# A change to a kernel

A Trainium2 kernel in Tile. Each change is traced through the code before it is run; then its result is given, and at the end why.

## The inputs

From the reference program:

~~~python
D_MODEL = 2048
BATCH = 1
SEQ = 512
DEPTH = 1
MIX_WIDTH = D_MODEL
SSM_WIDTH = D_MODEL // 2
CONV_WIDTH = MIX_WIDTH - SSM_WIDTH
SSM_CH_PER_GROUP = 16
SSM_GROUPS = SSM_WIDTH // SSM_CH_PER_GROUP
SSM_STATE = 64
IN_WIDTH = SSM_WIDTH + 2 * CONV_WIDTH
CONV_K = 31
N_EXPERT_GROUPS = 4
EXPERTS_PER_GROUP = 8
N_EXPERTS = N_EXPERT_GROUPS * EXPERTS_PER_GROUP
EXPERT_TOP_K = 2
EXPERT_HIDDEN = D_MODEL // 8
PLE_DIM = 256
DEEPNORM_ALPHA = (2 * DEPTH) ** 0.25
DEEPNORM_BETA = (8 * DEPTH) ** -0.25
LN_EPS = 1e-5
LAMBDA_RE_MAX = -1e-4
DT_MIN = 1e-3
DT_MAX = 1e-1
kernel_name = 'hymba_s5_conformer_hmoe_deepnorm'
_first_inputs = setup_inputs
_narrow_inputs = setup_inputs
~~~

The reference program's inputs, by name, type and shape:

~~~text
x: float32 [1, 512, 2048]
p: float32 [1, 1, 512, 256]
w_in: float32 [1, 2048, 3072]
b_in: float32 [1, 3072]
lam_re: float32 [1, 64, 64]
lam_im: float32 [1, 64, 64]
log_dt: float32 [1, 64]
ssm_b_re: float32 [1, 64, 64, 16]
ssm_b_im: float32 [1, 64, 64, 16]
ssm_c_re: float32 [1, 64, 16, 64]
ssm_c_im: float32 [1, 64, 16, 64]
ssm_d: float32 [1, 1024]
w_glu: float32 [1, 1024, 1024]
b_glu: float32 [1, 1024]
w_dw: float32 [1, 31, 1024]
b_dw: float32 [1, 1024]
conv_ln_g: float32 [1, 1024]
conv_ln_b: float32 [1, 1024]
w_o: float32 [1, 2048, 2048]
b_o: float32 [1, 2048]
ln1_g: float32 [1, 2048]
ln1_b: float32 [1, 2048]
w_rg: float32 [1, 2048, 4]
b_rg: float32 [1, 4]
w_re: float32 [1, 2048, 32]
b_re: float32 [1, 32]
w_gate: float32 [1, 32, 2048, 256]
w_up: float32 [1, 32, 2048, 256]
w_down: float32 [1, 32, 256, 2048]
ln2_g: float32 [1, 2048]
ln2_b: float32 [1, 2048]
w_p: float32 [1, 256, 2048]
w_pg: float32 [1, 2048, 2048]
b_pg: float32 [1, 2048]
ln3_g: float32 [1, 2048]
ln3_b: float32 [1, 2048]
~~~

## The kernel

This version passes the check below. Parts that the changes do not touch are left out, as marked.

~~~python
import math
from contextlib import ExitStack
import concourse.bass as bass
import concourse.tile as tile
from concourse import mybir
from concourse.masks import make_identity
FT = mybir.dt.float32
FR = mybir.dt.float32r
I32 = mybir.dt.int32
AF = mybir.ActivationFunctionType
OP = mybir.AluOpType
AX = mybir.AxisListType
PSUM = bass.MemoryType.PSUM
DRAM = bass.MemoryType.DRAM
P = 128
D = 2048
S = 512
KD = D // P
NB = 8
NN = S // NB
NG = 64
CH = 16
GT = 8
NT = S // P
NE = 32
FH = 256
ALPHA = 2.0 ** 0.25
EPS = 1e-5
# ... lines 29 to 37 left out
GROUPS = [(30, 31), (0,), (3, 14, 23, 28), (2, 17, 25), (1, 24, 27), (5, 13, 15, 29), (6, 11, 16, 26), (7, 12, 18, 20),
          (8, 9, 19, 22), (4, 10, 21)]
NGR = len(GROUPS)
NM = max(len(g) for g in GROUPS)
NP = NM * NGR
NRING = 16
NSV = 2 * NT * (1 + 2 * NGR + NP)
def build(tc, I, out, dbg=None, stages=9):
    nc = tc.nc
    V = nc.vector
    A = nc.scalar
    G = nc.gpsimd
    T = nc.tensor
    dbg = dbg or {}
    top = ExitStack()
    cpool = top.enter_context(tc.tile_pool(reuse_waits="tile", name="cpool", bufs=1))
    rpool = top.enter_context(tc.tile_pool(reuse_waits="tile", name="rpool", bufs=1))
    dpool = top.enter_context(tc.tile_pool(reuse_waits="tile", name="dpool", bufs=1, space=DRAM))
    def dump(name, ap, sel=None):
        if name in dbg:
            nc.sync.dma_start(dbg[name] if sel is None else sel(dbg[name]), ap)
    turn = [0]
    def raw_load(src):
        t = rpool.tile([P, 2048], FT, name="raw", tag="raw", bufs=2)
        nc.sync.dma_start(t, src)
        return t
    def split(hi, lo, src, eng=V):
        A.copy(hi, src)
        eng.tensor_tensor(lo, src, hi.bitcast(FT), op=OP.subtract)
    def hsplit(pool, src, bufs, eng=V):
        hi = pool.tile([P, 1024], FR, name="whi", tag="whi", bufs=bufs)
        lo = pool.tile([P, 1024], FR, name="wlo", tag="wlo", bufs=bufs)
        split(hi, lo, src, eng)
        return hi, lo
    def wsplit(pool, raw, bufs, engs=(V, V)):
        return [hsplit(pool, raw[:, 1024 * q:1024 * q + 1024], bufs, engs[q]) for q in range(2)]
    def ahead(makers, n):
        made, left = [], list(makers)
        while left or made:
            while left and len(made) < (n if isinstance(n, int) else n[0]):
                made.append(left.pop(0)())
            yield made.pop(0)
    def mm3(ps, lh, ll, rh, rl, start, stop):
        T.matmul(ps, lh, rh, start=start, stop=False)
        T.matmul(ps, lh, rl, start=False, stop=False)
        T.matmul(ps, ll, rh, start=False, stop=stop)
# ... lines 84 to 91 left out
        def tile(self, shape, dtype=FT, name=None, bufs=1):
            n = 1
            for d in shape[1:]:
                n *= d
            v = self.t[:, self.n:self.n + n]
            self.n += n
            if dtype != FT:
                v = v.bitcast(dtype)
            if len(shape) == 3:
                v = v.rearrange("p (a b) -> p a b", b=shape[2])
            elif len(shape) == 4:
                v = v.rearrange("p (a b c) -> p a b c", b=shape[2], c=shape[3])
            elif len(shape) == 5:
                v = v.rearrange("p (a b c d) -> p a b c d", b=shape[2], c=shape[3], d=shape[4])
            return v
    def exp_parts(pool, x, shape, tag):
        def w(nm, dt=FT):
            return pool.tile(shape, dt, name=f"{tag}{nm}")
# ... lines 110 to 112 left out
        V.tensor_scalar(k, xc, LOG2E, MAGIC, op0=OP.mult, op1=OP.add)
# ... lines 114 to 118 left out
            V.scalar_tensor_tensor(h, h, cf, r, op0=OP.add, op1=OP.mult)
        V.tensor_scalar(k2, k, 127.0, 8388608.0, op0=OP.add, op1=OP.mult)
        V.tensor_copy(s, k2)
        return h, s.bitcast(FT)
# ... lines 123 to 131 stand in the diff
        V.tensor_scalar(f, f, -0.5, 1597463007.0, op0=OP.mult, op1=OP.add)
        V.tensor_copy(y, f)
# ... lines 134 to 140 stand in the diff
        mv = pool.tile([P, 2], FT, name="lnmv", tag=f"{tag}mv", bufs=2)
        V.bn_aggr(mv, stats)
        return mv[:, 0:1], rsqrt(pool, mv[:, 1:2], tag)
    def layer_norm(dst, t, mean, rstd, gain, bias):
        V.scalar_tensor_tensor(t, t, mean, gain, op0=OP.subtract, op1=OP.mult)
        V.scalar_tensor_tensor(dst, t, rstd, bias, op0=OP.mult, op1=OP.add)
    def row(pool, name, tag=None):
        t = pool.tile([P, D], FT, name=name, tag=tag or name)
        A.dma_start(t, I[name].broadcast_to([P, D]))
        return t
    def list_parts(sv):
        o = 2 * NT * (1 + 2 * NGR)
        return (sv[:, 2 * NT:o].rearrange("p (n a i) -> p n a i", n=2 * NT, a=2),
                sv[:, o:].rearrange("p (n e) -> p n e", n=2 * NT))
    def slot_lists(dst, dstw, hot, z, iof, sv, lp, lw):
        val, vw = list_parts(sv)
        V.tensor_tensor(hot, iof.unsqueeze(1).broadcast_to([P, 2 * NT, P]),
                        sv[:, 0:2 * NT].unsqueeze(2).broadcast_to([P, 2 * NT, P]), op=OP.is_equal)
        for n in range(2 * NT):
            T.matmul(lp[:, 0:2 * NGR], hot[:, n], val[:, n].rearrange("p a i -> p (a i)"), start=n == 0, stop=n == 2 * NT - 1)
        V.tensor_scalar(z, lp[:, 0:2 * NGR], 0.0, 1.0e6, op0=OP.is_equal, op1=OP.mult)
        V.scalar_tensor_tensor(z, lp[:, 0:2 * NGR], -1.0, z, op0=OP.add, op1=OP.add)
        V.tensor_copy(dst, z)
        for n in range(2 * NT):
            T.matmul(lw[:, 0:NP], hot[:, n], vw[:, n], start=n == 0, stop=n == 2 * NT - 1)
        V.tensor_copy(dstw, lw[:, 0:NP])
    ident = cpool.tile([P, P], FT, name="ident")
    make_identity(nc, ident)
    h_dram = dpool.tile([S, D], FT, name="h_dram")
    p_dram = dpool.tile([NT, 4, P, 512], FT, name="p_dram")
    y_dram = [dpool.tile([2 * S, D // 2], FT, name=f"y_dram{c}") for c in range(2)]
    s12 = cpool.tile([P, 72], FT, name="s12")
    tab = cpool.tile([P, NP + NGR + 1], I32, name="tab")
    sv_dram = dpool.tile([P, NSV], FT, name="sv_dram")
    ov_dram = dpool.tile([P, 7, (2 + NM) * NGR], I32, name="ov_dram")
    sl0 = cpool.tile([P, 2 * NGR], I32, name="sl0")
# ... lines 177 to 182 stand in the diff
    def conv_taps(ct, acc=None):
        spill = acc is None
        if spill:
            acc = cvp.tile([P, S], FT, name="acc", bufs=2)
        hc = hcs[ct]
        V.tensor_scalar(acc, hc[:, 0:S], wdw[:, ct, 0:1], bdw[:, ct:ct + 1], op0=OP.mult, op1=OP.add)
        for k in range(1, 31):
# ... lines 190 to 203 stand in the diff
                r = raw_load(I["xT"][c])
# ... lines 205 to 213 stand in the diff
            b_in = cvp.tile([P, 24], FT, name="b_in")
            A.dma_start(b_in, I["b_in"])
            dsk = tpool.tile([P, 8], FT, name="dsk")
            A.dma_start(dsk, I["ssm_d"])
            wdw = cvp.tile([P, 8, 31], FT, name="wdw")
            A.dma_start(wdw, I["w_dw"])
            bdw = cvp.tile([P, 8], FT, name="bdw")
            A.dma_start(bdw, I["b_dw"])
            sig = tpool.tile([P, 1], FT, name="sig")
            V.memset(sig[0:64], 1.0)
            V.memset(sig[64:128], -1.0)
            one = tpool.tile([P, 1], FT, name="one")
            V.memset(one, 1.0)
            hpi = tpool.tile([P, 1], FT, name="hpi")
            V.memset(hpi, math.pi / 2)
            setup = ExitStack()
            spool = setup.enter_context(tc.tile_pool(reuse_waits="tile", name="spool", bufs=1))
# ... lines 231 to 266 left out
            cs = spool.tile([P, 7, NG], FT, name="cs")
# ... lines 268 to 303 left out
            for n, b in ((1, 1), (2, 2), (4, 4)):
# ... lines 305 to 311 left out
                V.tensor_tensor(hr, hr, t4, op=OP.subtract)
# ... lines 313 to 316 left out
            Cb = tpool.tile([P, 8, 4, 6], FT, name="Cb")
            Sb = tpool.tile([P, 8, 4, 6], FT, name="Sb")
            for dst, srct in ((Cb, cs), (Sb, sn)):
                for hf in range(2):
                    ph = slice(64 * hf, 64 * hf + 64)
# ... lines 322 to 328 stand in the diff
                gs = slice(g0, g0 + GT)
                ba, bb, ca, cb = (vpool.tile([P, GT, CH], FT, name=n, bufs=1) for n in ("ba", "bb", "ca", "cb"))
                for t, a, b in ((ba, "ssm_b_re", "ssm_b_im"), (bb, "ssm_b_im", "ssm_b_re"),
                                (ca, "ssm_c_re", "ssm_c_im"), (cb, "ssm_c_im", "ssm_c_re")):
                    A.dma_start(t[0:64], I[a][:, gs])
                    A.dma_start(t[64:128], I[b][:, gs])
                E.tensor_scalar(ca, ca, sig, None, op0=OP.mult)
                E.tensor_scalar(cb, cb, sig, None, op0=OP.mult)
                bw = tpool.tile([P, GT, 2 * CH], FT, name="bw")
                sm = tpool.tile([P, GT, CH], FT, name="sm")
                qrb = qr[:, 0, gs].unsqueeze(2).broadcast_to([P, GT, CH])
                qib = qi[:, 0, gs].unsqueeze(2).broadcast_to([P, GT, CH])
# ... lines 341 to 347 left out
                def table(dst, x, y, ts):
                    sh = [P, GT, CH, NB]
# ... lines 350 to 384 left out
                cc = tpool.tile([P, 4, NN], FT, name="cc")
# ... lines 386 to 413 left out
            def ssm_tile(ft, u, tabs):
# ... lines 415 to 419 left out
                xp = bank("xp")
# ... lines 421 to 424 left out
                def scan():
# ... lines 426 to 439 left out
                    yp = bank("yp")
# ... lines 441 to 448 left out
                def activate(yp):
                    yb = vpool.tile([P, GT, NN], FT, name="yb", tag="xr", bufs=1)
                    A.copy(flat(yb), yp)
                    yd = dpool.tile([GT, P, NN], FT, name=f"yd{ft}")
                    A.dma_start(yd.rearrange("g q n -> q g n"), yb)
                    yc = vpool.tile([P, S], FT, name="yc", bufs=1)
                    A.dma_start(yc, yd.rearrange("g (h i) n -> (g h) (i n)", i=NB))
                    V.scalar_tensor_tensor(yc, u, dsk[:, ft:ft + 1], yc, op0=OP.mult, op1=OP.add)
                    dump("yssm", yc, lambda d: d[ft])
                    gl = vpool.tile([P, S], FT, name="gl", tag="xs", bufs=2)
                    A.activation(gl, yc, AF.Square)
                    A.activation(gl, gl, AF.Identity, scale=0.044715, bias=one)
                    V.tensor_tensor(gl, gl, yc, op=OP.mult)
                    A.activation(gl, gl, AF.Sigmoid, scale=GELU)
                    V.tensor_tensor(gl, yc, gl, op=OP.mult)
# ... lines 464 to 470 stand in the diff
                V.scalar_tensor_tensor(hc[:, 30:].rearrange("p (n i) -> p i n", i=NB),
                                       pv.rearrange("p (i n) -> p i n", i=NB), b_in[:, 8 + ct:9 + ct],
                                       sg.rearrange("p (i n) -> p i n", i=NB), op0=OP.add, op1=OP.mult)
                return hc
            slot = [0]
            waiting = []
            def later(n, fns):
                waiting.extend((slot[0] + n, fn) for fn in fns)
            def w_in_mm(hl):
                ps = bank("zp", 4)
                for k in range(KD):
                    wh, wl = hl[k // 8]
                    sl = slice(k % 8 * P, (k % 8 + 1) * P)
                    mm3(ps, wh[:, sl], wl[:, sl], xh[:, k], xl[:, k], k == 0, k == KD - 1)
                    if waiting and waiting[0][0] <= slot[0]:
                        waiting.pop(0)[1]()
                return ps
            gates = {}
# ... lines 489 to 494 stand in the diff
                    tabs[0] = ssm_tables(0)
                if kind == 0:
                    u = vpool.tile([P, S], FT, name="u", bufs=3)
                    A.activation(u, ps, AF.Identity, bias=b_in[:, j:j + 1])
                    ssm_tile(j, u, tabs.pop(j))
                    if j < 7:
                        tabs[j + 1] = ssm_tables(j + 1)
                elif kind == 1:
                    gates[j] = ps
                else:
# ... lines 505 to 513 stand in the diff
        yhl = [[y2.tile([P, KD, 2 * P], FR, name=f"y{a}{g}") for a in "hl"] for g in range(2)]
# ... lines 515 to 595 stand in the diff
            wrv = r[:, 0:576].rearrange("p (k e) -> p k e", k=KD)
# ... lines 597 to 642 stand in the diff
                nc.sync.dma_start(tt[m], I["x_tok"][m])
            st1 = [op_.tile([P, 4, 6], FT, name=f"st{m}") for m in range(NT)]
            wr = op_.tile([P, KD, 36], FT, name="wr")
            A.dma_start(wr, I["w_r"])
            lg = op_.tile([P, NT, 36], FT, name="lg")
            wts = op_.tile([P, 2, NT], FT, name="wts")
            l1T = op_.tile([P, 32], FT, name="l1T")
            A.dma_start(l1T, I["ln1_T"])
            G.tensor_tensor(wr, wr, l1T[:, 0:KD].unsqueeze(2).broadcast_to([P, KD, 36]), op=OP.mult)
            lacc = [op_.tile([P, 36], FT, name=f"la{m}") for m in range(NT)]
            g1 = row(op_, "ln1_g")
            b1 = row(op_, "ln1_b")
            ones = op_.tile([P, P], FT, name="ones")
            G.memset(ones, 1.0)
            iof = op_.tile([P, P], FT, name="iof")
            tri = op_.tile([P, P], FT, name="tri")
            ibx = op_.tile([P, 512], FT, name="boc", bufs=2)
            iot = ibx[:, 0:P].bitcast(I32)
            iop = op_.tile([P, NT], I32, name="iop")
            tokv = op_.tile([P, 2, NT, 2], FT, name="tokv")
            ecol = op_.tile([P, 1], FT, name="ecol")
            kb = op_.tile([P, NE], FT, name="kb")
            kbc = op_.tile([NE, 1], FT, name="kbc")
            G.iota(iot, pattern=[[1, P]], base=0, channel_multiplier=-1)
            G.tensor_copy(tri, iot)
            G.tensor_scalar(tri, tri, 0.0, None, op0=OP.is_gt)
            G.iota(iot, pattern=[[1, P]], base=0, channel_multiplier=0)
            G.tensor_copy(iof, iot)
            G.iota(iop, pattern=[[P, NT]], base=1, channel_multiplier=1)
            for j in range(2):
                G.tensor_copy(tokv[:, j, :, 0], iop)
                G.tensor_scalar(tokv[:, j, :, 1], tokv[:, j, :, 0], 2.0, float(j - 1), op0=OP.mult, op1=OP.add)
            G.tensor_scalar(ecol, tokv[:, 0, 0:1, 0], -1.0, None, op0=OP.add)
            G.tensor_scalar(kb, iof[:, 0:NE], -1.0, None, op0=OP.mult)
            G.memset(kb[:, 0:1], -1.0e5)
            G.memset(kb[:, NE - 1:NE], -2.0e5)
            kd_ = ibx[0:NE, P:P + NE]
            G.tensor_tensor(kd_, kb[0:NE], ident[0:NE, 0:NE], op=OP.mult)
# ... lines 681 to 692 stand in the diff
                    V.tensor_copy(lacc[m], lp[:, 0:36])
                else:
                    V.tensor_tensor(lacc[m], lacc[m], lp[:, 0:36], op=OP.add)
            def finish(m):
                mean, rstd = ln_stats(op_, st1[m], "s")
                nm = op_.tile([P, 1], FT, name="nm", bufs=2)
                V.scalar_tensor_tensor(nm, mean, -1.0, rstd, op0=OP.mult, op1=OP.mult)
                lt = op_.tile([P, 36], FT, name="lt", bufs=2)
                V.scalar_tensor_tensor(lt, s12[:, 0:36], nm, s12[:, 36:72], op0=OP.mult, op1=OP.add)
                V.scalar_tensor_tensor(lg[:, m], lacc[m], rstd, lt, op0=OP.mult, op1=OP.add)
                for q in range(4):
                    i = slice(q * 512, (q + 1) * 512)
                    t = tt[m][:, i]
                    if m < NT - 1:
                        layer_norm(t, t, mean, rstd, g1[:, i], b1[:, i])
                    else:
                        A.activation(t, t, AF.Identity, scale=rstd, bias=nm)
                        G.tensor_tensor(t, t, g1[:, i], op=OP.mult)
                        G.tensor_tensor(t, t, b1[:, i], op=OP.add)
                A.dma_start(h_dram[m * P:(m + 1) * P], tt[m])
                dump("h", tt[m], lambda d: d[m * P:(m + 1) * P])
            for c in range(4):
                cs_ = slice(c * 512, (c + 1) * 512)
                boc = op_.tile([P, 512], FT, name="boc", bufs=2)
                A.dma_start(boc, I["b_o"][:, cs_].broadcast_to([P, 512]))
# ... lines 718 to 724 stand in the diff
                    logits(m, c)
                if c < 3:
                    for q in range(0 if c else 2, 4):
                        hl = next(w_o)
                        for m in range(NT):
                            o_mm(ps[m], m, q, hl)
                    for m in range(NT):
                        evac(m)
                else:
                    hls = [next(w_o) for q in range(4)]
                    for m in range(NT):
                        for q in range(4):
                            o_mm(ps[m], m, q, hls[q])
# ... lines 738 to 740 left out
            rp1 = Carve(op_.tile([P, D], FT, name="rsc1", tag="tt1"))
# ... lines 742 to 756 left out
            def first_max(mx, x, n, tag, oh=None):
# ... lines 758 to 761 left out
                V.tensor_tensor(oh, oh, mn.unsqueeze(2).broadcast_to([P, NT, n]), op=OP.is_equal)
# ... lines 763 to 766 left out
            V.tensor_tensor(em.rearrange("p t (g e) -> p t g e", g=4), el.rearrange("p t (g e) -> p t g e", g=4),
                            pen.unsqueeze(3).broadcast_to([P, NT, 4, 8]), op=OP.add)
            v0, v1 = rt("v0", NT), rt("v1", NT)
            V.tensor_reduce(v0, em, axis=AX.X, op=OP.max)
            oo = rt("oo", 2, NT, NE)
            oh0 = first_max(v0, em, NE, "a", oo[:, 0])
            V.scalar_tensor_tensor(em, oh0, -2.0 * BIG, em, op0=OP.mult, op1=OP.add)
            V.tensor_reduce(v1, em, axis=AX.X, op=OP.max)
# ... lines 775 to 786 stand in the diff
            rkv = rk[:, 0:NT * NE].rearrange("p (t e) -> p t e", t=NT)
            E32 = slice(0, NE)
            ccol, kcol, rcol, krow = rt("ccol", 1)[E32], rt("kcol", 1)[E32], rt("rcol", 1)[E32], rt("krow", NE)[E32]
            gt, gm, om, scol = rt("gt", NE)[E32], rt("gm", NP)[0:NP], rt("om", 3, NP)[E32], rt("scol", 1)[0:NP]
            V.tensor_copy(ccol, cc[E32, 0:1])
# ... lines 792 to 803 stand in the diff
            T.matmul(ba_[:, 0:NP], ones[0:NP], gm, start=True, stop=True)
            sv = rt("sv", NSV)
            pos = sv[:, 0:2 * NT]
            val, vw = list_parts(sv)
            pt = rp1.tile([P, 2, NT, NE], FT)
            pt2 = pt.rearrange("p j t e -> p (j t) e")
            rtok, pbase = rt("rtok", 2 * NT), rt("pbase", 2 * NT)
            e2 = [P, 2, NT, NE]
            V.tensor_tensor(pt, oo, rkv.unsqueeze(1).broadcast_to(e2), op=OP.mult)
            V.tensor_reduce(pos, pt2, axis=AX.X, op=OP.add)
            V.tensor_tensor(pt, oo, rr[:, 0:NE].unsqueeze(1).unsqueeze(1).broadcast_to(e2), op=OP.mult)
            V.tensor_reduce(rtok, pt2, axis=AX.X, op=OP.add)
            by_place, pw = (rp1.tile([P, 2 * NT, NP], FT) for _ in range(2))
# ... lines 817 to 823 left out
            v4 = [P, 2 * NT, 2, NGR]
            V.tensor_tensor(val, ing.unsqueeze(2).broadcast_to(v4),
                            tokv.rearrange("p j t a -> p (j t) a").unsqueeze(3).broadcast_to(v4), op=OP.mult)
            for j, w in enumerate((ecol[E32], ccol)):
                V.tensor_scalar(om[:, j], om[:, 2], w, None, op0=OP.mult)
            T.matmul(od[:, 0:2 * NP], ones[E32], om[:, 0:2].rearrange("p a e -> p (a e)"), start=True, stop=True)
            V.tensor_tensor(v1, v1, v0, op=OP.subtract)
            ex = rt("ex", NT)
            exp_of(rp, ex, v1, [P, NT], "et")
            V.tensor_scalar(v0, ex, 1.0, None, op0=OP.add)
            V.reciprocal(v0, v0)
            V.tensor_tensor(wts[:, 0], v0, gprob, op=OP.mult)
# ... lines 836 to 842 stand in the diff
            V.tensor_reduce(gcn, od[:, NP:2 * NP].rearrange("p (m g) -> p g m", m=NM), axis=AX.X, op=OP.add)
            V.tensor_reduce(cmax, gcn, axis=AX.X, op=OP.max)
            V.tensor_copy(tab[:, NP:NP + NGR], gcn)
# ... lines 846 to 852 stand in the diff
        ep2 = s5.enter_context(tc.tile_pool(reuse_waits="tile", name="ep2", bufs=1))
        def bank(name, bufs=1):
            return psE.tile([P, 512], FT, name=name, tag=name, bufs=bufs)
# ... lines 856 to 862 stand in the diff
        xth = ep.tile([P, KD, P], FR, name="xth")
        xtl = ep.tile([P, KD, P], FR, name="xtl")
        ring += [big(ep, f"ring{n}") for n in range(12, 14)]
        ob = big(ep, "ob")
        turn, wturn = [0], [0]
        def ring_load(src, after=None):
# ... lines 869 to 874 left out
        def ring_split(raw, engs=(V, V)):
            r = []
            for q in range(2):
                hl = whl[wturn[0] % len(whl)]
# ... lines 879 to 893 left out
        class Group:
# ... lines 895 to 902 left out
            def up(self, j, qs):
                if 0 in qs:
                    self.gu = bank("gu", 2)
                for q in qs:
                    hl = self.made[j, q] if (j, q) in self.made else ring_split(self.load(j, q))
                    for kk in range(4):
                        k = 4 * q + kk
                        wh, wl = hl[kk // 2]
                        wv = slice(kk % 2 * 512, kk % 2 * 512 + 512)
# ... lines 912 to 924 left out
            def down(self, j):
                if j == 0:
                    self.outs = [bank("dps", 4) for _ in range(4)]
                for q in range(2):
                    hl = ring_split(self.load(j, 4 + q))
                    for c in range(2):
                        wv = slice(c * 512, c * 512 + 512)
                        for k in range(2):
                            wh, wl = hl[k]
# ... lines 934 to 959 left out
        at_ = [ep.tile([P, 2, P], FR, name=f"at{a}", bufs=2) for a in "hl" for _ in range(2)]
# ... lines 961 to 976 left out
        with tc.If(most > P):
            sv = ob
            nc.sync.dma_start(sv[:, 0:NSV], sv_dram)
            cv = Carve(sv[:, NSV:])
            iot, iof, z, lw = cv.tile([P, P], I32), cv.tile([P, P]), cv.tile([P, 2 * NGR]), cv.tile([P, NP])
# ... lines 982 to 984 left out
            hot = gxs[1][:, 0:2 * NT * P].rearrange("p (n s) -> p n s", n=2 * NT)
# ... lines 986 to 1030 left out
    with ExitStack() as s5:
        psF = s5.enter_context(tc.tile_pool(reuse_waits="tile", name="psF", bufs=1, space=PSUM))
        def bank(name, bufs=1):
            return psF.tile([P, 512], FT, name=name, tag=name, bufs=bufs)
        fh = s5.enter_context(tc.tile_pool(reuse_waits="tile", name="fh", bufs=1))
# ... lines 1036 to 1043 left out
        wF = s5.enter_context(tc.tile_pool(reuse_waits="tile", name="wF", bufs=1))
        fystk = ExitStack()
        fy = fystk.enter_context(tc.tile_pool(reuse_waits="tile", name="fy", bufs=1))
        flip = [0]
        def load_h(m, after=None):
# ... lines 1049 to 1058 left out
        raws = [rpool.tile([P, D], FT, name="raw", tag="raw", bufs=2) for _ in range(2)] + [h2[2], h2[3]]
# ... lines 1060 to 1078 left out
        def f_mm(ps, m, q, hl):
            ms = slice(m * P, (m + 1) * P)
            for kk in range(4):
                wh, wl = hl[kk // 2]
                wv = slice(kk % 2 * 512, kk % 2 * 512 + 512)
                k = 4 * q + kk
                mm3(ps, h2h[:, k, ms], h2l[:, k, ms], wh[:, wv], wl[:, wv], k == 0, k == KD - 1)
        def gate(m, c, ps, bpg):
            cs_ = slice(c * 512, (c + 1) * 512)
            flip[0] ^= 1
            o, sg = fpws[flip[0]], fsgs[flip[0]]
# ... lines 1090 to 1099 left out
        def total(m):
            t = h2[m]
            st2 = fh.tile([P, 4, 6], FT, name="st2", bufs=2)
            if m:
                rs = [rpool.tile([P, 2, 1024], FT, name="raw", tag="raw", bufs=2) for _ in range(2)]
# ... lines 1105 to 1112 left out
            else:
                rs = y0
# ... lines 1115 to 1143 left out
        fp = s5.enter_context(tc.tile_pool(reuse_waits="tile", name="fp", bufs=1))
        h2h = fp.tile([P, KD, S], FR, name="h2h")
        h2l = fp.tile([P, KD, S], FR, name="h2l")
        for c in range(4):
# ... lines 1148 to 1151 left out
            if c in (1, 2):
                for q in range(4):
                    hl = next(w_pg)
# ... lines 1155 to 1245 left out
~~~

## The check

Each version is built for the chip and then run in the instruction-level simulator with its race detector on. The run must end, and the outputs must be finite and agree with the reference within bounds. A version can fail by a data race, a semaphore race, a deadlock, NaN or inf, wrong values, a read of memory that it has not written, or a refusal by the build. The simulator fills memory that was never written with NaN and refuses most reads of bytes that still belong to an earlier tile. Tile gives a tile its slot at its first write; tiles of one tag take their slots in the order in which the code first writes them, while other ready work may be reordered; a deadlock over slots is found when the kernel is built.

## Change 1, to the kernel above

~~~diff
--- before.py
+++ after.py
@@ -123,9 +123,9 @@
     def exp_of(pool, dst, x, shape, tag):
         h, s2 = exp_parts(pool, x, shape, tag)
         V.scalar_tensor_tensor(dst, h, 1.0, s2, op0=OP.add, op1=OP.mult)
-    def rsqrt(pool, v, tag):
+    def rsqrt(pool, v, tag, n=1):
         def w(nm, dt=FT):
-            return pool.tile([P, 1], dt, name=f"ln{nm}", tag=f"{tag}{nm}", bufs=2)
+            return pool.tile([P, n], dt, name=f"ln{nm}", tag=f"{tag}{nm}", bufs=2)
         u, f, y, q = w("u"), w("f"), w("y", I32), w("q")
         V.tensor_scalar(u, v, EPS, None, op0=OP.add)
         V.tensor_copy(f, u.bitcast(I32))
@@ -134,7 +134,11 @@
         yf = y.bitcast(FT)
         V.tensor_scalar(u, u, -0.5, None, op0=OP.mult)
         for _ in range(3):
-            V.scalar_tensor_tensor(q, yf, u, yf, op0=OP.mult, op1=OP.mult)
+            if n == 1:
+                V.scalar_tensor_tensor(q, yf, u, yf, op0=OP.mult, op1=OP.mult)
+            else:
+                V.tensor_tensor(q, yf, u, op=OP.mult)
+                V.tensor_tensor(q, q, yf, op=OP.mult)
             V.scalar_tensor_tensor(yf, q, 1.5, yf, op0=OP.add, op1=OP.mult)
         return yf
     def ln_stats(pool, stats, tag):
@@ -177,6 +181,8 @@
     wt0 = cpool.tile([P, NP], FT, name="wt0")
     z_dram = [dpool.tile([P, S], FT, name=f"z_dram{j}") for j in range(8)]
     c_dram = [dpool.tile([P, S], FT, name=f"c_dram{j}") for j in range(8)]
+    wstk = top.enter_context(ExitStack())
+    wA = wstk.enter_context(tc.tile_pool(reuse_waits="tile", name="wA", bufs=1, side="right"))
     cstk = top.enter_context(ExitStack())
     cvp = cstk.enter_context(tc.tile_pool(reuse_waits="tile", name="cvp", bufs=1, side="right"))
     hcs = []
@@ -190,14 +196,20 @@
             V.scalar_tensor_tensor(acc, hc[:, k:k + S], wdw[:, ct, k:k + 1], acc, op0=OP.mult, op1=OP.add)
         if spill:
             nc.sync.dma_start(c_dram[ct], acc)
+    psA_ = ExitStack()
+    psA = psA_.enter_context(tc.tile_pool(reuse_waits="tile", name="psA", bufs=1, space=PSUM))
+    bturn = {"ops": 0, "htp": 0}
+    def bank(name, bufs=1):
+        if name in bturn:
+            n = bturn[name]
+            bturn[name] += 1
+            name, bufs = (("zp", 4) if n % 5 < 4 else ("xp", 1)) if name == "ops" else (("wps", "kps")[n % 2], 1)
+        return psA.tile([P, 512], FT, name=name, tag=name, bufs=bufs)
     if True:
         with ExitStack() as s2:
-            psA = s2.enter_context(tc.tile_pool(reuse_waits="tile", name="psA", bufs=1, space=PSUM))
             xpool = s2.enter_context(tc.tile_pool(reuse_waits="tile", name="xpool", bufs=1))
-            wA = s2.enter_context(tc.tile_pool(reuse_waits="tile", name="wA", bufs=1))
-            tpool = s2.enter_context(tc.tile_pool(reuse_waits="tile", name="tpool", bufs=1))
-            def bank(name, bufs=1):
-                return psA.tile([P, 512], FT, name=name, tag=name, bufs=bufs)
+            vstk = ExitStack()
+            tpool = vstk.enter_context(tc.tile_pool(reuse_waits="tile", name="tpool", bufs=1))
             xh = xpool.tile([P, KD, S], FR, name="xh")
             xl = xpool.tile([P, KD, S], FR, name="xl")
             def load_x(c):
@@ -205,9 +217,10 @@
                 rv = r.rearrange("p (k t) -> p k t", k=4)
                 split(xh[:, 4 * c:4 * c + 4, :], xl[:, 4 * c:4 * c + 4, :], rv)
             order = [8, 16, 0, 9, 17, 1, 10, 18, 2, 3, 11, 19, 4, 12, 20, 5, 6, 7, 13, 21, 14, 22, 15, 23]
-            makers = [lambda f=f: wsplit(wA, raw_load(I["w_in"][f]), 4) for f in order]
+            srcs = ([I["w_in"][f] for f in order] + [I["w_glu"][q] for q in range(4)] +
+                    [I["w_o"][0, q] for q in range(2)] + [I["w_p"][q] for q in range(2)])
             load_x(0)
-            w_in = ahead(makers, 2)
+            w_in = ahead([lambda a=a: wsplit(wA, raw_load(a), 4) for a in srcs], 2)
             w_first = next(w_in)
             for c in range(1, 4):
                 load_x(c)
@@ -322,7 +335,7 @@
                     V.tensor_copy(dst[ph].rearrange("p t g j -> p j t g"),
                                   srct[ph, 1:7].rearrange("p j (t u g) -> p j t u g", t=8, u=2)[:, :, :, hf])
             setup.close()
-            vpool = s2.enter_context(tc.tile_pool(reuse_waits="tile", name="vpool", bufs=2))
+            vpool = vstk.enter_context(tc.tile_pool(reuse_waits="tile", name="vpool", bufs=2))
             E = G
             def ssm_tables(ft):
                 g0 = GT * ft
@@ -464,7 +477,7 @@
                     nc.sync.dma_start(z_dram[ft], gl)
                 later(2, [lambda g=g: x_mm(g) for g in range(GT)])
             def conv_gate(ct, pv, pg):
-                sg = vpool.tile([P, S], FT, name="sg", bufs=1)
+                sg = cvp.tile([P, S], FT, name="sg", bufs=1)
                 A.activation(sg, pg, AF.Sigmoid, bias=b_in[:, 16 + ct:17 + ct])
                 hc = cvp.tile([P, 30 + S], FT, name="hc", bufs=3)
                 G.memset(hc[:, 0:30], 0.0)
@@ -489,6 +502,23 @@
             tabs = {}
             for s_, f in enumerate(order):
                 slot[0] = s_
+                if s_ == 22:
+                    assert not waiting
+                    vstk.close()
+                    lstk = ExitStack()
+                    lp_ = lstk.enter_context(tc.tile_pool(reuse_waits="tile", name="lnp", bufs=1, side="right"))
+                    gstk = ExitStack()
+                    gp_ = gstk.enter_context(tc.tile_pool(reuse_waits="tile", name="gp", bufs=1, side="right"))
+                    hcv = lp_.tile([P, 8, S], FT, name="hcv")
+                    zraw = gp_.tile([P, 8, S], FT, name="zraw")
+                    zh = gp_.tile([P, 8, S], FR, name="zh")
+                    zl = gp_.tile([P, 8, S], FR, name="zl")
+                    for k in range(8):
+                        nc.sync.dma_start(zraw[:, k], z_dram[k])
+                        split(zh[:, k], zl[:, k], zraw[:, k])
+                    for k in range(6):
+                        nc.sync.dma_start(hcv[:, k], c_dram[k])
+                    conv_taps(6, hcv[:, 6])
                 ps = w_in_mm(w_first if s_ == 0 else next(w_in))
                 kind, j = f // 8, f % 8
                 if s_ == 2:
@@ -505,9 +535,6 @@
                     hcs.append(conv_gate(j, gates.pop(j), ps))
                     if 1 <= j < 7:
                         conv_taps(j - 1)
-            slot[0] += 99
-            while waiting:
-                waiting.pop(0)[1]()
     s1 = top.enter_context(ExitStack())
     if True:
         y2 = s1.enter_context(tc.tile_pool(reuse_waits="tile", name="y2", bufs=1))
@@ -515,81 +542,104 @@
         def split_tokens(k, src):
             for g in range(2):
                 split(yhl[g][0][:, k], yhl[g][1][:, k], src[:, g * 2 * P:(g + 1) * 2 * P], V)
-        lstk = ExitStack()
-        lp_ = lstk.enter_context(tc.tile_pool(reuse_waits="tile", name="lnp", bufs=1, side="right"))
-        pstk = ExitStack()
-        psB = pstk.enter_context(tc.tile_pool(reuse_waits="tile", name="psB", bufs=1, space=PSUM))
-        def bank(name, bufs=1):
-            return psB.tile([P, 512], FT, name=name, tag=name, bufs=bufs)
-        hcv = lp_.tile([P, 8, S], FT, name="hcv")
+        conv_taps(7, hcv[:, 7])
         lng = lp_.tile([P, 8], FT, name="lng")
         A.dma_start(lng, I["conv_ln_g"])
         lnb = lp_.tile([P, 8], FT, name="lnb")
         A.dma_start(lnb, I["conv_ln_b"])
+        bgl = lp_.tile([P, 8], FT, name="bgl")
+        A.dma_start(bgl, I["b_glu"])
         onesd = lp_.tile([P, P], FT, name="onesd")
-        G.memset(onesd, 1.0 / 1024)
-        epsc = lp_.tile([P, 1], FT, name="epsc")
-        G.memset(epsc, EPS)
+        G.memset(onesd, 1.0 / 768)
+        ones1 = lp_.tile([P, P], FT, name="ones1")
+        G.memset(ones1, 1.0)
+        onec = lp_.tile([P, 1], FT, name="onec")
+        G.memset(onec, 1.0 / 1024)
+        near = lp_.tile([P, S], FT, name="near")
+        G.tensor_tensor(near, hcv[:, 0], hcv[:, 1], op=OP.add)
+        for k in range(2, 6):
+            G.tensor_tensor(near, near, hcv[:, k], op=OP.add)
+        ps = bank("htp")
+        T.matmul(ps, onesd, near, start=True, stop=True)
+        A.copy(near, ps)
+        sqs = lp_.tile([P, S], FT, name="sqs")
+        for k in range(8):
+            E_ = V if k == 7 else G
+            E_.tensor_tensor(hcv[:, k], hcv[:, k], near, op=OP.subtract)
+            sq = sqs if k == 0 else lp_.tile([P, S], FT, name="sq", tag="csg", bufs=2)
+            A.activation(sq, hcv[:, k], AF.Square)
+            if 0 < k < 7:
+                G.tensor_tensor(sqs, sqs, sq, op=OP.add)
+        pt = bank("yp")
+        for m in range(NT):
+            ms = slice(m * P, (m + 1) * P)
+            for o, a, b in ((0, hcv[:, 6, ms], hcv[:, 7, ms]), (NT, sqs[:, ms], sq[:, ms])):
+                T.matmul(pt[:, o + m:o + m + 1], a, onec, start=True, stop=False)
+                T.matmul(pt[:, o + m:o + m + 1], b, onec, start=False, stop=True)
+        d4, v4 = lp_.tile([P, NT], FT, name="d4"), lp_.tile([P, NT], FT, name="v4")
+        V.tensor_copy(d4, pt[:, 0:NT])
+        V.tensor_tensor(v4, d4, d4, op=OP.mult)
+        V.tensor_tensor(v4, pt[:, NT:2 * NT], v4, op=OP.subtract)
+        rs4 = rsqrt(lp_, v4, "c", NT)
+        V.scalar_tensor_tensor(d4, d4, -1.0, rs4, op0=OP.mult, op1=OP.mult)
+        sh = [P, NT, P]
+        rows = []
+        for x, n in ((rs4, "sqs"), (d4, "near")):
+            t = lp_.tile(sh, FT, name="diag", tag=n)
+            V.tensor_tensor(t, ident.unsqueeze(1).broadcast_to(sh), x.unsqueeze(2).broadcast_to(sh), op=OP.mult)
+            r = bank("htp")
+            T.matmul(r, ones1, t.rearrange("p m t -> p (m t)"), start=True, stop=True)
+            rows.append(r)
+        rs_, ps = rows
+        sh_ = lp_.tile([P, S], FT, name="sh_")
+        A.copy(sh_, ps)
+        for q in range(4):
+            hl = next(w_in)
+            for f in range(2):
+                wh, wl = hl[f]
+                ps = bank("ops")
+                for k in range(8):
+                    sl = slice(k * P, (k + 1) * P)
+                    mm3(ps, wh[:, sl], wl[:, sl], zh[:, k], zl[:, k], k == 0, k == 7)
+                ft = 2 * q + f
+                sg = lp_.tile([P, S], FT, name="gsg", tag="ycv", bufs=2)
+                A.activation(sg, ps, AF.Sigmoid, bias=bgl[:, ft:ft + 1])
+                V.tensor_tensor(sg, zraw[:, ft], sg, op=OP.mult)
+                split_tokens(ft, sg)
+                dump("ys", sg, lambda d: d[ft])
+        gstk.close()
+        def o_mm(ps, m, q, hl):
+            ms = slice(m % 2 * P, (m % 2 + 1) * P)
+            for kk in range(4):
+                wh, wl = hl[kk // 2]
+                wv = slice(kk % 2 * 512, kk % 2 * 512 + 512)
+                k = 4 * q + kk
+                mm3(ps, yhl[m // 2][0][:, k, ms], yhl[m // 2][1][:, k, ms], wh[:, wv], wl[:, wv], k == 0, k == KD - 1)
+        ps0 = [bank("ops") for _ in range(NT)]
+        for q in range(2):
+            hl = next(w_in)
+            for m in range(NT):
+                o_mm(ps0[m], m, q, hl)
+        wB = s1.enter_context(tc.tile_pool(reuse_waits="tile", name="wB", bufs=1))
         with ExitStack() as s3:
-            gp_ = s3.enter_context(tc.tile_pool(reuse_waits="tile", name="gp", bufs=1))
-            zraw = gp_.tile([P, 8, S], FT, name="zraw")
-            zh = gp_.tile([P, 8, S], FR, name="zh")
-            zl = gp_.tile([P, 8, S], FR, name="zl")
-            bgl = gp_.tile([P, 8], FT, name="bgl")
-            A.dma_start(bgl, I["b_glu"])
-            for k in range(8):
-                nc.sync.dma_start(zraw[:, k], z_dram[k])
-                split(zh[:, k], zl[:, k], zraw[:, k])
-            w_glu = ahead([lambda q=q: wsplit(gp_, raw_load(I["w_glu"][q]), 4) for q in range(4)], 2)
-            for q in range(4):
-                hl = next(w_glu)
-                for f in range(2):
-                    wh, wl = hl[f]
-                    ps = bank("gps", 5)
-                    for k in range(8):
-                        sl = slice(k * P, (k + 1) * P)
-                        mm3(ps, wh[:, sl], wl[:, sl], zh[:, k], zl[:, k], k == 0, k == 7)
-                    ft = 2 * q + f
-                    sg = gp_.tile([P, S], FT, name="gsg", bufs=2)
-                    A.activation(sg, ps, AF.Sigmoid, bias=bgl[:, ft:ft + 1])
-                    V.tensor_tensor(sg, zraw[:, ft], sg, op=OP.mult)
-                    split_tokens(ft, sg)
-                    dump("ys", sg, lambda d: d[ft])
-                if q == 0:
-                    for k in range(6):
-                        nc.sync.dma_start(hcv[:, k], c_dram[k])
-                    conv_taps(6, hcv[:, 6])
-                if q == 1:
-                    conv_taps(7, hcv[:, 7])
-                    pm = bank("pm")
-                    for k in range(8):
-                        T.matmul(pm, onesd, hcv[:, k], start=k == 0, stop=k == 7)
-                    pq = bank("pq")
-                    for k in range(8):
-                        V.tensor_tensor(hcv[:, k], hcv[:, k], pm, op=OP.subtract)
-                        sq = lp_.tile([P, S], FT, name="sq", bufs=2)
-                        A.activation(sq, hcv[:, k], AF.Square)
-                        T.matmul(pq, onesd, sq, start=k == 0, stop=k == 7)
-                    rs = lp_.tile([P, S], FT, name="rs")
-                    A.activation(rs, pq, AF.Sqrt, bias=epsc)
-                    V.reciprocal(rs, rs)
+            pp = s3.enter_context(tc.tile_pool(reuse_waits="tile", name="pp", bufs=1))
+            ptr = rpool.tile([P, 2048], FT, name="raw", tag="raw", bufs=2)
+            nc.sync.dma_start(ptr[:, 0:1024], I["pT"])
+            pth, ptl = hsplit(wB, ptr[:, 0:1024], 4)
             for q in range(2):
-                ptr = rpool.tile([P, 2048], FT, name="raw", tag="raw", bufs=2)
-                nc.sync.dma_start(ptr[:, 0:1024], I["pT"])
-                pth, ptl = hsplit(gp_, ptr[:, 0:1024], 4)
-                hl = wsplit(gp_, raw_load(I["w_p"][q]), 4)
+                hl = next(w_in)
                 for c in range(2):
                     for m in range(NT):
-                        ps = bank("gps", 5)
+                        ps = bank("xp") if m % 2 else bank("yp")
                         for k in range(2):
                             wh, wl = hl[k]
                             wv = slice(c * 512, c * 512 + 512)
                             ms = slice(k * S + m * P, k * S + (m + 1) * P)
                             mm3(ps, pth[:, ms], ptl[:, ms], wh[:, wv], wl[:, wv], k == 0, k == 1)
-                        pe_ = gp_.tile([P, 512], FT, name="gsg", bufs=2)
+                        pe_ = pp.tile([P, 512], FT, name="pe", bufs=2)
                         A.copy(pe_, ps)
                         nc.sync.dma_start(p_dram[m, 2 * q + c], pe_)
-            r = rpool.tile([P, 2048], FT, name="raw", tag="raw", bufs=2)
+            r = pp.tile([P, 1796], FT, name="wgb")
             A.dma_start(r[:, 0:KD * 36], I["w_r"].rearrange("p k e -> p (k e)"))
             A.dma_start(r[:, 576:608], I["ln1_T"])
             A.dma_start(r[:, 1760:1796], I["b_r"].broadcast_to([P, 36]))
@@ -597,46 +647,27 @@
             wgb = r[:, 608:1760].rearrange("p (k e) -> p k e", k=KD)
             for j in range(2):
                 V.tensor_tensor(wgb[:, :, 36 * j:36 * j + 36], wrv, r[:, 576 + 16 * j:592 + 16 * j].unsqueeze(2).broadcast_to([P, KD, 36]), op=OP.mult)
-            ps = bank("s12")
+            ps = bank("htp")
             for k in range(KD):
-                T.matmul(ps[:, 0:72], onesd, wgb[:, k], start=k == 0, stop=k == KD - 1)
-            V.tensor_scalar(s12, ps[:, 0:72], 1024.0, None, op0=OP.mult)
+                T.matmul(ps[:, 0:72], ones1, wgb[:, k], start=k == 0, stop=k == KD - 1)
+            V.tensor_scalar(s12, ps[:, 0:72], 1.0, None, op0=OP.mult)
             V.tensor_tensor(s12[:, 36:72], s12[:, 36:72], r[:, 1760:1796], op=OP.add)
-        def conv_norm():
-            for k in range(8):
-                hk = hcv[:, k]
-                V.tensor_tensor(hk, hk, rs, op=OP.mult)
-                sg = lp_.tile([P, S], FT, name="csg", bufs=2)
-                A.activation(sg, hk, AF.Sigmoid, scale=lng[:, k:k + 1], bias=lnb[:, k:k + 1])
-                V.tensor_scalar(hk, hk, lng[:, k:k + 1], lnb[:, k:k + 1], op0=OP.mult, op1=OP.add)
-                yc = lp_.tile([P, S], FT, name="ycv", bufs=2)
-                V.tensor_tensor(yc.rearrange("p (i n) -> p n i", i=NB), hk.rearrange("p (n i) -> p n i", i=NB),
-                                sg.rearrange("p (n i) -> p n i", i=NB), op=OP.mult)
-                split_tokens(8 + k, yc)
-                dump("yc", yc, lambda d: d[k])
-        pstk.close()
+        for k in range(8):
+            hk = hcv[:, k]
+            V.tensor_tensor(hk, hk, rs_, op=OP.mult)
+            G.tensor_tensor(hk, hk, sh_, op=OP.add)
+            sg = lp_.tile([P, S], FT, name="csg", bufs=2)
+            A.activation(sg, hk, AF.Sigmoid, scale=lng[:, k:k + 1], bias=lnb[:, k:k + 1])
+            A.activation(hk, hk, AF.Identity, scale=lng[:, k:k + 1], bias=lnb[:, k:k + 1])
+            yc = lp_.tile([P, S], FT, name="ycv", bufs=2)
+            V.tensor_tensor(yc.rearrange("p (i n) -> p n i", i=NB), hk.rearrange("p (n i) -> p n i", i=NB),
+                            sg.rearrange("p (n i) -> p n i", i=NB), op=OP.mult)
+            split_tokens(8 + k, yc)
+            dump("yc", yc, lambda d: d[k])
+        lstk.close()
+        cstk.close()
         with ExitStack() as s3:
-            psC = s3.enter_context(tc.tile_pool(reuse_waits="tile", name="psC", bufs=1, space=PSUM))
-            wC = s3.enter_context(tc.tile_pool(reuse_waits="tile", name="wC", bufs=1))
-            def bank(name, bufs=1):
-                return psC.tile([P, 512], FT, name=name, tag=name, bufs=bufs)
-            half = lambda c, q: (lambda: wsplit(wC, raw_load(I["w_o"][c, q]), 8))
-            w_o = ahead([half(c, q) for c in range(4) for q in range(4)], 3)
-            def o_mm(ps, m, q, hl):
-                ms = slice(m % 2 * P, (m % 2 + 1) * P)
-                for kk in range(4):
-                    wh, wl = hl[kk // 2]
-                    wv = slice(kk % 2 * 512, kk % 2 * 512 + 512)
-                    k = 4 * q + kk
-                    mm3(ps, yhl[m // 2][0][:, k, ms], yhl[m // 2][1][:, k, ms], wh[:, wv], wl[:, wv], k == 0, k == KD - 1)
-            ps0 = [bank("ops", 5) for _ in range(NT)]
-            for q in range(2):
-                hl = next(w_o)
-                for m in range(NT):
-                    o_mm(ps0[m], m, q, hl)
-            conv_norm()
-            lstk.close()
-            cstk.close()
+            w_o = ahead([lambda c=c, q=q: wsplit(wA if q % 2 else wB, raw_load(I["w_o"][c, q]), 4) for c in range(4) for q in range(0 if c else 2, 4)], 3)
             op_ = s3.enter_context(tc.tile_pool(reuse_waits="tile", name="op", bufs=1, side="right"))
             tt = [op_.tile([P, D], FT, name=f"tt{m}") for m in range(NT)]
             for m in range(NT):
@@ -681,12 +712,12 @@
             V.tensor_reduce(kbc, kd_, axis=AX.X, op=OP.add)
             def logits(m, c):
                 hT = op_.tile([P, 4, P], FT, name="hT", bufs=2)
-                ps = bank("htp", 2)
+                ps = bank("htp")
                 for kk in range(4):
                     k = 4 * c + kk
                     T.transpose(ps[:, kk * P:(kk + 1) * P], tt[m][:, k * P:(k + 1) * P], ident)
                 A.copy(hT.rearrange("p k t -> p (k t)"), ps)
-                lp = bank("lps")
+                lp = bank("yp")
                 for kk in range(4):
                     T.matmul(lp[:, 0:36], hT[:, kk], wr[:, 4 * c + kk], start=kk == 0, stop=kk == 3)
                 if c == 0:
@@ -718,7 +749,7 @@
                 for m in range(NT):
                     A.mul(tt[m][:, cs_], tt[m][:, cs_], ALPHA)
                     G.tensor_tensor(tt[m][:, cs_], tt[m][:, cs_], boc, op=OP.add)
-                ps = [bank("ops", 5) for _ in range(NT)] if c else ps0
+                ps = [bank("ops") for _ in range(NT)] if c else ps0
                 def evac(m):
                     V.tensor_tensor(tt[m][:, cs_], ps[m], tt[m][:, cs_], op=OP.add)
                     V.bn_stats(st1[m][:, c], tt[m][:, cs_])
@@ -775,12 +806,12 @@
             oh1 = first_max(v1, em, NE, "b", oo[:, 1])
             oh = rt("oh", NT, NE)
             V.tensor_tensor(oh, oh0, oh1, op=OP.add)
-            cn, cc = bank("ops", 5), bank("ops", 5)
+            cn, cc = bank("ops"), bank("ops")
             for j in range(NT):
                 T.matmul(cc[0:NE, 0:1], oh[:, j], ones[:, 0:1], start=j == 0, stop=j == NT - 1)
             for j in range(NT):
                 T.matmul(cn[:, 0:NE], ones, oh[:, j], start=j == 0, stop=j == NT - 1)
-            rk = bank("lps")
+            rk = bank("yp")
             T.matmul(rk[:, 0:NT * NE], tri, oh.rearrange("p t e -> p (t e)"), start=True, stop=False)
             for j in range(1, NT):
                 T.matmul(rk[:, j * NE:NT * NE], ones, oh[:, 0:NT - j].rearrange("p t e -> p (t e)"), start=False, stop=j == NT - 1)
@@ -792,12 +823,12 @@
             V.scalar_tensor_tensor(kcol, ccol, float(NE), kbc, op0=OP.mult, op1=OP.add)
             V.scalar_tensor_tensor(krow, cn[E32, 0:NE], float(NE), kb[E32], op0=OP.mult, op1=OP.add)
             V.tensor_scalar(gt, krow, kcol, None, op0=OP.is_lt)
-            rr, rc = bank("ops", 5), bank("ops", 5)
+            rr, rc = bank("ops"), bank("ops")
             T.matmul(rc[E32, 0:1], gt, ones[E32, 0:1], start=True, stop=True)
             T.matmul(rr[:, 0:NE], ones[E32], gt, start=True, stop=True)
             V.tensor_copy(rcol, rc[E32, 0:1])
             V.tensor_scalar(om[:, 2], rank[E32], rcol, None, op0=OP.is_equal)
-            cs, ba_, od = bank("ops", 5), bank("ops", 5), bank("ops", 5)
+            cs, ba_, od = bank("ops"), bank("ops"), bank("ops")
             T.matmul(cs[0:NP, 0:1], om[:, 2], ccol, start=True, stop=True)
             V.tensor_copy(scol, cs[0:NP, 0:1])
             V.tensor_scalar(gm, grp, scol, None, op0=OP.mult)
@@ -836,7 +867,7 @@
             V.tensor_tensor(wts[:, 1], wts[:, 0], ex, op=OP.mult)
             V.tensor_tensor(vw, by_place, wts.rearrange("p j t -> p (j t)").unsqueeze(2).broadcast_to([P, 2 * NT, NP]), op=OP.mult)
             hot = op_.tile([P, 2 * NT, P], FT, name="hot", tag="ln1_g")
-            slot_lists(sl0, wt0, hot, rp1.tile([P, 2 * NGR], FT), iof, sv, bank("htp", 2), bank("htp", 2))
+            slot_lists(sl0, wt0, hot, rp1.tile([P, 2 * NGR], FT), iof, sv, bank("htp"), bank("htp"))
             gcn = rp1.tile([P, NGR], FT)
             cmax = rp1.tile([P, 1], FT)
             V.tensor_copy(tab[:, 0:NP], od[:, 0:NP])
@@ -846,7 +877,9 @@
             V.tensor_copy(tab[:, NP + NGR:], cmax)
             A.dma_start(sv_dram, sv)
             dump("sl0", sl0); dump("wts", wts)
+    psA_.close()
     s1.close()
+    wstk.close()
     s5 = top.enter_context(ExitStack())
     if True:
         psE = s5.enter_context(tc.tile_pool(reuse_waits="tile", name="psE", bufs=1, space=PSUM))
@@ -856,7 +889,8 @@
         def big(pool, name):
             return pool.tile([P, D], FT, name=name)
         ring = [rpool.tile([P, D], FT, name="raw", tag="raw", bufs=2) for _ in range(2)] + [big(ep2, f"ring{n}") for n in range(2, 12)]
-        whl = [[ep2.tile([P, 1024], FR, name=f"w{a}{n}") for a in "hl"] for n in range(4)]
+        ew = s5.enter_context(tc.tile_pool(reuse_waits="tile", name="ew", bufs=1, side="right"))
+        whl = [[ew.tile([P, 1024], FR, name=f"w{a}{n}") for a in "hl"] for n in range(4)]
         gxs = [big(ep2, f"gx{j}") for j in range(2)]
         ep2.tile([P, 16], FT, name="pad")
         ep = s5.enter_context(tc.tile_pool(reuse_waits="tile", name="ep", bufs=1))
~~~

### Trace

1. Hunks in order.
   - `rsqrt` takes width `n`; two `tensor_tensor` replace the fused op when `n != 1`.
   - `wA` moves to the right side and outlives phase A.
   - `psA` becomes the only PSUM pool until the expert phase. `bank` maps "ops" by a counter to `zp`/`xp`, and "htp" to `wps`/`kps`.
   - `srcs` appends `w_glu`, half of `w_o[0]` and `w_p` to the `w_in` stream.
   - `vpool`/`tpool` go into `vstk`; `sg` of `conv_gate` moves to `cvp`.
   - At `s_ == 22`, `vstk` closes, `lnp` and `gp` open, and z and conv rows load.
   - The final drain of `waiting` is removed.
   - The conv layer norm is rewritten (`near`, `sqs`, `d4`, `v4`, diagonal broadcast).
   - GLU, the first `o_mm` halves, and the `w_p` products use `wA` and `psA`. `wB` and `pp` open.
   - `conv_norm` becomes inline code after the `w_p` block.
   - `w_o` alternates `wA`/`wB`. Later `bank` calls are renamed.
   - `psA_` and `wstk` close; `whl` moves to pool `ew` on the right.

2. `rsqrt` with n=4. `V.tensor_tensor(q, yf, u)` then `V.tensor_tensor(q, q, yf)` gives y·u·y, as the fused op does. `u` becomes −0.5·(v+eps) beforehand. Shapes are [P, 4] throughout, and Tile adds the same-engine waits. Closed.

3. Conv norm arithmetic. `near` sums rows 0..5 and `onesd` is 1/768, so after the subtraction those six rows sum to zero over 768 channels. The remaining mean is the sum over rows 6 and 7 times `onec` = 1/1024, which is what `pt[:, 0:NT]` gets. `sqs` is written by k=0 and gains k=1..6; `sq` of k=7 enters as `b`. So E[x²] − d² is right. Each VectorE op has one PSUM input (`pt`, `rs_`). GpSimd touches only SBUF (`near`, `hcv`, `sqs`, `sh_`). The eight groups in `pt` share a bank, but each finishes its start/stop pair before the next start clears bits, so the PSUM rule of the Trainium skill on two open groups is kept. Closed.

4. Does the space fit at `s_ == 22`? Left side: `cpool` 512+288+224+96+160 = 1280, raw 16384, `xpool` 65536: 83200. Right side: `wA` 32768. `cvp` is acc 4096, hc 6528, sg 2048, wdw 992, b_in 96 and bdw 32: 13792. `lnp` is hcv 16384, near 2048, sqs 2048, csg 4096, ycv 4096, sh_ 2048, two ones 1024, small tiles about 448: 32192. `gp` is 49152. Right 127904. The total is 211104 against about 212992 usable (224−16 KiB). It fits on the printed tiles.
   In the `op` phase: left 17664+65536+32768 = 115968, `wA` 32768. `op_` is about 63936 from the printed tiles (tt 32768, g1 and b1 16384, boc 4096, hT 4096, the rest about 6600). That makes 212672, also inside. Left-out lines could add tiles; the printed lines show no overflow.

5. Pool stacks. The right side opens `wA`, `cvp`, `lnp`, `gp` and closes `gstk`, `lstk`, `cstk`, then `op`, then `wstk`. The order is last in, first out. On the left, `tpool` and `vpool` close at slot 22 before `xpool` ends. `assert not waiting` concerns items queued by `later`; the last u is j=7 at order index 17, and its chain is partly left out, so it is not judged.

6. "htp" counter. Call 0 (`near` mean) is `wps`, calls 1 and 2 (`rows`) are `kps` and `wps`, call 3 (s12) is `kps`. `rs_` sits in `kps` and its last readers are the eight `V.tensor_tensor(hk, hk, rs_, ...)`, later in code than the s12 matmuls. Does s12 block them? Those readers need only `hcv` and `rs_`, with nothing from s12, so the scheduler may run them while s12 waits for its slot. Closed by reordering, with no cycle.

7. "ops" counter. The first callers are the GLU loop: q 0..3 times f 0..1, eight calls, n = 0..7. They give zp, zp, zp, zp, xp, zp, zp, zp, and each is released by its Sigmoid. Then `ps0 = [bank("ops") for _ in range(NT)]` takes n = 8, 9, 10, 11. The remainders are 3, 4, 0, 1, so `ps0` = zp, **xp**, zp, zp. Thus `ps0[1]` owns the one `xp` slot from its first matmul, `o_mm(ps0[1], 1, 0, hl)`.

8. When is that slot free? `ps0[1]` is last read by `V.tensor_tensor(tt[m][:, cs_], ps[m], ...)` in `evac(1)` at c=0, where `ps = ... if c else ps0`. That evacuation follows `o_mm(ps[1], 1, q, hl)` for q = 2 and 3.

9. Between the two stand the `w_p` products: `ps = bank("xp") if m % 2 else bank("yp")`. At q=0, c=0, m=0 takes `yp`. At m=1 the matmul wants `xp`, bufs 1, still owned by `ps0[1]`. Tiles of one tag are first written in code order, so it waits for `evac(1)`. Can the later `o_mm` for q=2,3 simply run first, as the readers in step 6 did?

10. Their weights decide. `w_o` starts at (0,2) in `wB` and (0,3) in `wA`, by `wA if q % 2 else wB`. `wB` holds `pth` in one of four slots, so (0,2) takes two free ones. `wA` has four `whi` and four `wlo` slots, two of each per source. `srcs` has 24+4+2+2 = 32 entries; the last two, `w_p[0]` and `w_p[1]`, fill all four slots after `w_o[0,0]` and `w_o[0,1]` release them. The tiles of (0,3) come next in the same tags of `wA`, so they need the slots of `w_p[0]`.

11. `w_p[0]` is released only after all its products at q=0, m=1 and m=3 included: `wh, wl = hl[k]` is read for every c and m. `w_p[1]` is likewise read by products that queue behind for `xp`. So no `wA` slot comes free.

12. The cycle: `w_p[0]` product m=1 needs `xp`. `xp` needs `evac(1)`. `evac(1)` needs `o_mm` of q=3. That needs `w_o(0,3)` in `wA`, which needs `w_p[0]` released, which needs product m=1. Every link is a data dependency or a slot in fixed tag order, so reordering cannot break it. Could (0,3) be written before `w_p[1]`? Same tag, code order: no.

13. Remaining places. The later "ops" groups (c ≥ 1) go round five banks, much as the five-slot tag did. `lps` becoming `yp` and the two "htp" banks of `slot_lists` have separate slots. `ew` on the right opens after `wstk.close()`. No further fault is shown.

14. Weighing: the arithmetic, operand legality and printed space close, the space narrowly. The `xp`/`wA` cycle holds on every schedule and is met when slots are assigned, before any simulated instruction. A space refusal caused by unseen tiles could precede it, and no printed line shows one. The forecast is that the build finds a deadlock over slots.

Verdict before the run: it deadlocks (chance of passing: 5 in 100).

### Result

The version deadlocked.

~~~text
DeadlockException: Deadlock detected!
Tile xp_4170 (needed by I-4171, InstMatmult from kernel.py::81) is waiting for a slot of tag 'xp' (without tag= or offset=, a tile's tag is its name) of pool 'psA' (bufs=1); all of that tag's slots are held by xp_4019.
Tile yp_4200 (needed by I-4201, InstMatmult from kernel.py::81) is waiting for a slot of tag 'yp' (without tag= or offset=, a tile's tag is its name) of pool 'psA' (bufs=1); all of that tag's slots are held by yp_4180.
Tile whi_4514 (needed by I-4516, InstTensorCopy from kernel.py::65) is waiting for a slot of tag 'whi' (without tag= or offset=, a tile's tag is its name) of pool 'wA' (bufs=4); all of that tag's slots are held by whi_4082, whi_4086, whi_4152, whi_4156.
Tile raw_4712 (needed by I-4713, InstDMACopy from kernel.py::62) is waiting for a slot of tag 'raw' (without tag= or offset=, a tile's tag is its name) of pool 'rpool' (bufs=2); all of that tag's slots are held by raw_4512, raw_4580.
Tile zp_4709 (needed by I-4734, InstMatmult from kernel.py::81) is waiting for a slot of tag 'zp' (without tag= or offset=, a tile's tag is its name) of pool 'psA' (bufs=4); all of that tag's slots are held by zp_4018, zp_4020, zp_4021, zp_4708.
If the tiles on a line above must be live at the same time, raise bufs= for their tag or give some of them another tag.
  line 1275, in kernel: with tile.TileContext(nc, schedule_with_timeline_sim=True) as tc:
~~~

## Trying a fix

Steps 7 to 12 found this fault: xp_4019 is `ps0[1]`, xp_4170 a `w_p` product, and whi_4514 waits in wA behind `w_p` weights. A repair must keep `xp` free for those products; four explicit `zp` slots hold `ps0`.

~~~diff
--- before.py
+++ after.py
@@ -616,5 +616,5 @@
                 k = 4 * q + kk
                 mm3(ps, yhl[m // 2][0][:, k, ms], yhl[m // 2][1][:, k, ms], wh[:, wv], wl[:, wv], k == 0, k == KD - 1)
-        ps0 = [bank("ops") for _ in range(NT)]
+        ps0 = [bank("zp", 4) for _ in range(NT)]
         for q in range(2):
             hl = next(w_in)
~~~

The `w_p` products then find `xp` free after the GLU Sigmoid, release `wA`, and let the later `o_mm` and `evac` calls follow. The "ops" counter now resumes at 8 for c=1, giving zp, xp, zp, zp; each zp waits only for an earlier evacuation. No bank or byte is added. A race hidden by the deadlock remains the main risk. Chance of passing: 80 in 100.

The patched version passed the check.

The run confirms that with `xp` free the build orders the program and the check passes; the patched version was not run on a chip. The patch cures the fault for the check. It gives up one overlap: `ps0` fills all four `zp` slots, so the first c=1 bank waits for an evacuation at c=0. Asking `bank("zp", 4)` for odd m in the `w_p` loop, with `ps0` left alone, is another place to mend, since `ps0` then holds only three of the four `zp` slots; it was not run. So a repair need not keep `xp` free, as the text before the patch says it must: it is enough that the products find some slot.

## Why change 1 failed

The rule that decides is in the message and in `bufs`: a tile waits until a slot of its tag is free, and `xp` has one. A tile held until a later evacuation must not take the last slot of a tag when work which that evacuation needs must still get a slot of that tag and none can come free before the evacuation.

Before the change, the `w_p` products used the tag "gps" of `psB` and weights in `gp_`, and stood in the code before `ps0` took "ops" in `psC`.

On a chip. The build stops while the instructions are being ordered, so no program exists and nothing reaches a chip.

The trace in hindsight. The forecast of a deadlock was right. Step 7 decided it, by carrying the counter through the eight GLU calls; steps 9 to 12 closed the cycle.

The finding of step 6, that the turns of `kps` and `wps` make no cycle, is borne out by the pass of the patched version. Step 5 left the unseen chain behind `assert not waiting` unjudged; the assertion held. Step 4 left unseen tiles open; the patched version adds no tile and was built, so the space suffices.

To carry over. When PSUM tags are merged behind a call counter, carry the counter through every earlier caller to learn which tag each long-lived accumulator gets. Then check that no work which its evacuation depends on, through data or through slots such as those of the weights, needs a slot of that tag while none can come free before the evacuation.
